# A change to a kernel

A Trainium2 kernel in Tile. Each change is traced through the code before it is run; then its result is given, and at the end why.

## The inputs

From the reference program:

~~~python
D_MODEL = 1024
BATCH = 1
SEQ = 2048
DEPTH = 1
D_MIX = D_MODEL
D_A = D_MIX // 2
D_B = D_MIX - D_A
CHUNK = 128
H_A = 4
HD_A = D_A // H_A
H_B = 4
HD_B = D_B // H_B
CONV_W = 31
D_FF = 4 * D_MODEL
IN_COLS = 2 * D_A + 2 * D_B
EPS = 1e-6
kernel_name = "hybrid_sgu_conformer_conv_block"
_drawn_inputs = setup_inputs
def setup_inputs(seed: int = 0) -> dict:
    key = jax.random.key(seed)
    ks = jax.random.split(key, 20)
    f32 = jnp.float32
    nrm = lambda k, shape, scale: jax.random.normal(k, shape, f32) * scale
    return {
        "x": jax.random.normal(ks[0], (BATCH, SEQ, D_MODEL), f32),
        "norm1_g": 1.0 + nrm(ks[1], (DEPTH, D_MODEL), 0.05),
        "w_in": nrm(ks[2], (DEPTH, D_MODEL, IN_COLS), D_MODEL ** -0.5),
        "sgu_ln_g": 1.0 + nrm(ks[3], (DEPTH, D_A), 0.05),
        "sgu_ln_b": nrm(ks[4], (DEPTH, D_A), 0.02),
        "sgu_w": nrm(ks[5], (DEPTH, H_A, CHUNK, CHUNK), CHUNK ** -0.5),
        "sgu_b": 1.0 + nrm(ks[6], (DEPTH, H_A, CHUNK), 0.1),
        "conv_w": nrm(ks[7], (DEPTH, CONV_W, D_B), CONV_W ** -0.5),
        "conv_b": nrm(ks[8], (DEPTH, D_B), 0.02),
        "conv_ln_g": 1.0 + nrm(ks[9], (DEPTH, D_B), 0.05),
        "conv_ln_b": nrm(ks[10], (DEPTH, D_B), 0.02),
        "w_out": nrm(ks[11], (DEPTH, D_MIX, D_MODEL), D_MIX ** -0.5),
        "norm2_g": 1.0 + nrm(ks[12], (DEPTH, D_MODEL), 0.05),
        "w_ff1": nrm(ks[13], (DEPTH, D_MODEL, D_FF), D_MODEL ** -0.5),
        "w_ff2": nrm(ks[14], (DEPTH, D_FF, D_MODEL), D_FF ** -0.5),
        "final_g": 1.0 + nrm(ks[15], (D_MODEL,), 0.05),
    }
def setup_inputs(seed=0):
    import zlib
    import numpy as np
    out = dict(_drawn_inputs(seed))
    spreads = {}
    factors = {'sgu_ln_g': 4.247,
     'sgu_ln_b': 24.792,
     'conv_b': 4.045,
     'conv_ln_b': 7.055,
     'conv_ln_g': 3.636,
     'sgu_b': 2.922}
    for name, (base, spread) in spreads.items():
        noise = np.random.default_rng([zlib.crc32(name.encode()), seed]).standard_normal(out[name].shape)
        drawn = base * np.exp(spread * noise) if base else spread * noise
        out[name] = __import__('jax').numpy.asarray(drawn.astype(out[name].dtype))
    for name, factor in factors.items():
        out[name] = (out[name] * factor).astype(out[name].dtype)
    return out
~~~

## The kernel

This version passes the check below.

~~~python
from contextlib import ExitStack
from itertools import chain
import concourse.bass as bass
import concourse.tile as tile
from concourse import mybir
from concourse.masks import make_identity
from concourse._compat import with_exitstack
F32 = mybir.dt.float32
F32R = mybir.dt.float32r
BF16 = mybir.dt.bfloat16
AF = mybir.ActivationFunctionType
ALU = mybir.AluOpType
P = 128
D = 1024
S = 2048
NB = 4
TB = 512
KD = D // P
NF = 32
TAPS = 31
HALO = TAPS - 1
EPS = 1e-6
V_G1, V_G2, V_LNG, V_LNB, V_CB, V_CG, V_CBE = 0, 8, 16, 20, 24, 28, 32
V_FG = 36
V_CW = 44
NV = V_CW + 4 * TAPS
SLOTS = 42
G_SLOTS = 7
T_SLOTS = 10
AHEAD = 3
LAG = 1.5
W2_PACE = (0.3, 0.2, 0.65, 0.5)
SLACK = 2.0
ORDER = (1, 5, 6, 2, 7, 3, 4)
ORDER2 = (1, 2, 5, 6, 7, 3, 4)
GPS_LEAD = [5.0]
class Clock:
    def __init__(self):
        self.time = 0.0
class Clocked:
    def __init__(self, engine, cost, clock=None):
        self.engine, self.cost, self.clock = engine, cost, clock or Clock()
    @property
    def time(self):
        return self.clock.time
    @time.setter
    def time(self, t):
        self.clock.time = t
    def __getattr__(self, name):
        op = getattr(self.engine, name)
        def call(out, *args, **kwargs):
            n = 1
            for d in out.shape[1:]:
                n *= d
            self.time += self.cost(n)
            return op(out, *args, **kwargs)
        return call
@with_exitstack
def hybrid_block_kernel(
    ctx: ExitStack,
    tc: tile.TileContext,
    x: bass.AP,
    xt: bass.AP,
    w_ct: bass.AP,
    w_v: bass.AP,
    w_o: bass.AP,
    w_1: bass.AP,
    w_2: bass.AP,
    sgu_wt: bass.AP,
    sgu_b: bass.AP,
    vecs: bass.AP,
    out: bass.AP,
):
    nc = tc.nc
    dve = Clocked(nc.vector, lambda n: 0.35 if n <= 128 else 0.17 + n / 960.0)
    dcv = Clocked(nc.vector, lambda n: 0.26 + n / 960.0, dve.clock)
    dsb = Clocked(nc.vector, lambda n: 0.22 + n / 512.0 if n <= 512 else n / 640.0, dve.clock)
    gps = Clocked(nc.gpsimd, lambda n: 0.35 + n / 488.0)
    pe = Clocked(nc.tensor, lambda n: 0.0135 + n / 2400.0)
    pe4 = Clocked(nc.tensor, lambda n: 0.0135 + n / 600.0, pe.clock)
    const = ctx.enter_context(tc.tile_pool(name="const", bufs=1))
    small = ctx.enter_context(tc.tile_pool(name="small", bufs=4))
    dram = ctx.enter_context(tc.tile_pool(name="dram", bufs=1, space=bass.MemoryType.DRAM))
    def pool(stack, name, bufs, psum=False):
        return stack.enter_context(tc.tile_pool(
            name=name, bufs=bufs, reuse_waits="tile",
            space=bass.MemoryType.PSUM if psum else bass.MemoryType.SB))
    slots = pool(ctx, "slots", SLOTS)
    gpool = pool(ctx, "gpool", G_SLOTS)
    t2 = pool(ctx, "t2", T_SLOTS)
    wsum = pool(ctx, "wsum", 6)
    banks = {}
    early = ctx.enter_context(ExitStack())
    banks["mm"] = pool(early, "ps_mm", 5, True)
    banks["cv"] = pool(early, "ps_cv", 1, True)
    banks["tp"] = pool(early, "ps_tp", 2, True)
    p_d = dram.tile([2, 4, P, 2, TB], F32, name="p_d")
    x1_d = dram.tile([NB, 4, P, 1024], F32, name="x1_d")
    f_d = [dram.tile([8, 4, P, 2, TB], F32, name=f"f_d{i}") for i in range(2)]
    w2_d = dram.tile([8, 7, 2, P, 2, 512], F32, name="w2_d")
    w1_d = dram.tile([2, 7, P, 2, 512], F32, name="w1_d")
    def slot(name, dtype=F32):
        return slots.tile([P, 1024], dtype, tag="s", name=name)
    def slot2(name):
        return slots.tile([P, 2, 512], F32R, tag="s", name=name)
    def tmp(name, dtype=F32):
        return t2.tile([P, 512], dtype, tag="tmp", name=name)
    def bank(kind, name):
        return banks[kind].tile([P, 512], F32, tag=kind, name=name)
    def mm_tile(name):
        return bank("mm", name)
    def tp_tile(name):
        return bank("tp", name)
    def tiny(name, n=4):
        return small.tile([P, n], F32, tag=f"{name}{n}", name=name)
    def act_pair(name):
        return slot(f"{name}_hi", F32R), slot(f"{name}_lo", F32R)
    def split(src, hi, lo):
        nc.scalar.copy(hi, src)
        rest(src, hi, lo)
    def rest(src, hi, lo):
        n = src.shape[1]
        for e in (gps, dsb):
            e.time = max(e.time, pe.time - 8.0)
        e = gps if gps.time < max(pe.time + GPS_LEAD[0], dsb.time - 2.0) else dsb
        e.tensor_tensor(lo, src, hi.bitcast(F32), op=ALU.subtract)
    def split2(src, name):
        o = slot2(name)
        split(src, o[:, 0, :], o[:, 1, :])
        return o
    def halves(pair):
        return [(pair[0][:, a * 512:a * 512 + 512], pair[1][:, a * 512:a * 512 + 512])
                for a in range(2)]
    def mm3(ps, lhs, rhs, start, stop):
        (lh, ll), (rh, rl) = lhs, rhs
        for n, (a, b) in enumerate(((lh, rh), (lh, rl), (ll, rh))):
            pe.matmul(ps, a, b, start=start and n == 0, stop=stop and n == 2,
                      skip_group_check=True)
    def blk(hl, k):
        sl = slice(k * P, k * P + P)
        return hl[0][:, sl], hl[1][:, sl]
    def col_ap(c):
        return w_ct[c].rearrange("p k c -> p (k c)")
    stage_weights = {
        "g": [col_ap(c) for j in range(4) for c in (12 + j, 8 + j)],
        "v": [w_v[kp].rearrange("p a c -> p (a c)") for kp in range(4)]
        + [col_ap(j) for j in range(4)],
        "o": [w_o[n, a] for n in range(4) for a in range(2)],
    }
    stream = [ap for stage in "vgvgvgovgooo" for ap in stage_weights[stage]]
    raws, loaded = [], []
    taken = [0]
    def load_w(n):
        while len(raws) < min(n, len(stream)):
            raw = slot("raw")
            nc.sync.dma_start(raw, stream[len(raws)])
            raws.append(raw)
    def prefetch(n):
        while len(loaded) < min(n, len(stream)):
            load_w(len(loaded) + 1)
            hi, lo = act_pair("w")
            split(raws[len(loaded)], hi, lo)
            loaded.append((hi, lo))
            load_w(len(loaded) + 1)
    def next_w(ahead=AHEAD):
        prefetch(taken[0] + 1 + ahead)
        taken[0] += 1
        return loaded[taken[0] - 1]
    vec = const.tile([P, NV], F32, name="vec")
    nc.sync.dma_start(vec, vecs)
    ident = const.tile([P, P], F32, name="ident")
    make_identity(nc, ident)
    ones = const.tile([P, P], F32, name="ones")
    nc.vector.memset(ones, 1.0)
    nhalf = const.tile([P, 1], F32, name="nhalf")
    nc.vector.memset(nhalf, -0.5)
    wt = const.tile([P, 4, P], F32, name="wt")
    cbias = const.tile([P, 4, P], F32, name="cbias")
    def v(off, j):
        return vec[:, off + j:off + j + 1]
    def rsqrt(dst, src, mul):
        n = dst.shape[1]
        ve = tiny("ve")
        dve.tensor_scalar(ve[:, :n], src, mul, EPS, op0=ALU.mult, op1=ALU.add)
        nc.gpsimd.tensor_tensor(dst, ve[:, :n], nhalf.to_broadcast([P, n]), op=ALU.pow)
    def centre(mv, rs):
        rsqrt(rs, mv[:, :, 1], 1.0)
        nb = tiny("nb")
        dve.scalar_tensor_tensor(nb, mv[:, :, 0], -1.0, rs, op0=ALU.mult, op1=ALU.mult)
        return nb
    waiting, chains, tails = [], [], []
    def conv_chain(j, g, dst):
        acc = bank("cv", "acc")
        c = None
        for k in range(TAPS):
            cw = V_CW + j * TAPS + k
            w = vec[:, cw:cw + 1]
            if k == 0:
                dcv.tensor_scalar(acc, g[:, 0:TB], w, v(V_CB, j), op0=ALU.mult, op1=ALU.add)
            else:
                if k == TAPS - 1:
                    c = tmp("c")
                dcv.scalar_tensor_tensor(
                    acc if c is None else c, g[:, k:k + TB], w, acc, op0=ALU.mult, op1=ALU.add)
            yield
        tails.append([dve.time + LAG, conv_tail(j, c, dst)])
    def conv_tail(j, c, dst):
        pt = tp_tile("ct")
        st = small.tile([P, 4, 6], F32, tag="st", name="st")
        mv = small.tile([P, 4, 2], F32, tag="mv", name="mv")
        rs = tiny("rs")
        for i in range(4):
            pe4.transpose(pt[:, i * P:(i + 1) * P], c[:, i * P:(i + 1) * P], ident)
        for i in range(4):
            dve.bn_stats(st[:, i, :], pt[:, i * P:(i + 1) * P])
        for i in range(4):
            dve.bn_aggr(mv[:, i, :], st[:, i, :])
        nb = centre(mv, rs)
        yield dve.time + 2 * LAG
        for i in range(4):
            nc.scalar.activation(
                c[:, i * P:(i + 1) * P], pt[:, i * P:(i + 1) * P], AF.Identity,
                scale=rs[:, i:i + 1], bias=nb[:, i:i + 1])
        yield dve.time + LAG
        pb = tp_tile("cb")
        for i in range(4):
            pe4.transpose(pb[:, i * P:(i + 1) * P], c[:, i * P:(i + 1) * P], ident)
        y = dst.place(4 + j, "y")
        nc.scalar.activation(y, pb, AF.Silu, scale=v(V_CG, j), bias=v(V_CBE, j))
        dst.done(4 + j)
        yield None
    def background():
        for t in list(tails):
            if pe.time >= t[0]:
                t[0] = next(t[1])
                if t[0] is None:
                    tails.remove(t)
        while dve.time < pe.time - SLACK:
            while len(chains) < 1 and waiting:
                chains.append(waiting.pop(0))
            if not chains:
                dve.time = max(dve.time, pe.time - SLACK)
                return
            ch = chains.pop(0)
            if next(ch, 0) != 0:
                chains.append(ch)
    class Parts:
        def __init__(self, b):
            self.b, self.at, self.pairs, self.ready = b, [None] * KD, [None] * 4, set()
        def claim(self, *pairs):
            for p in pairs:
                if self.pairs[p] is None:
                    self.pairs[p] = slot("part")
                    for a in range(2):
                        self.at[2 * p + a] = self.pairs[p][:, a * 512:a * 512 + 512]
        def place(self, k, name):
            if self.b < 2:
                self.claim(k // 2)
            else:
                self.at[k] = tmp(name)
            return self.at[k]
        def done(self, k):
            self.ready.add(k)
            if self.b >= 2:
                nc.sync.dma_start(p_d[self.b - 2, k // 2, :, k % 2, :], self.at[k])
        def reload(self):
            for p in range(4):
                while not {2 * p, 2 * p + 1} <= self.ready:
                    yield
                self.claim(p)
                nc.sync.dma_start(
                    self.pairs[p].rearrange("p (a t) -> p a t", a=2), p_d[self.b - 2, p])
                yield
    h = [[] for _ in range(NB)]
    parts = [Parts(b) for b in range(NB)]
    mix = [[] for _ in range(NB)]
    xr = [[] for _ in range(NB)]
    acc = [[] for _ in range(NB)]
    xt1 = [[] for _ in range(NB)]
    r2 = [const.tile([P, 4], F32, name=f"r2_{b}") for b in range(NB)]
    queue = []
    def tick(n=2):
        while n and queue:
            if next(queue[0], 0) == 0:
                queue.pop(0)
            else:
                n -= 1
        background()
    slow = []
    def stage_tick():
        put_off()
        if slow and next(slow[0], 0) == 0:
            slow.pop(0)
        tick()
    def drain(left=0):
        while len(queue) > left:
            if next(queue[0], 0) == 0:
                queue.pop(0)
            elif waiting or chains or tails:
                pe.time += 0.1
                background()
    def norm1(b, r):
        ss = tiny("ss")
        xin = []
        def load(i):
            xin.append(slot("xin"))
            nc.sync.dma_start(xin[i], x[(4 * b + i) * P:(4 * b + i + 1) * P, :])
        load(0)
        for i in range(4):
            if i < 3:
                load(i + 1)
            yield
            junk = t2.tile([P, 1024], BF16, tag="tmp", name="junk")
            nc.scalar.activation(junk, xin[i], AF.Square, accum_out=ss[:, i:i + 1])
        rsqrt(r, ss, 1.0 / D)
    def spread(r, ps):
        dg = tmp("dg")
        n = r.shape[1]
        dsb.tensor_tensor(
            dg.rearrange("p (n t) -> p n t", t=P)[:, :n, :],
            ident.unsqueeze(1).to_broadcast([P, n, P]),
            r.unsqueeze(2).to_broadcast([P, n, P]), op=ALU.mult)
        yield
        pe4.matmul(ps, ones, dg[:, :n * P], start=True, stop=True)
    def make_h(b, h):
        r = tiny("r1")
        yield from norm1(b, r)
        yield
        ps = tp_tile("rbc")
        yield from spread(r, ps)
        hf = []
        def load(k):
            hf.append(tmp("hf"))
            nc.sync.dma_start(hf[k], xt[b, k // 2, :, k % 2, :])
        load(0)
        for k in range(KD):
            if k < KD - 1:
                load(k + 1)
            yield
            if k % 2 == 0:
                pair = halves(act_pair("h"))
            dve.scalar_tensor_tensor(
                hf[k], hf[k], v(V_G1, k), ps, op0=ALU.mult, op1=ALU.mult)
            split(hf[k], *pair[k % 2])
            h.append(pair[k % 2])
    def split_mix(src, mix):
        pair = None
        for k in range(KD):
            if k % 2 == 0:
                pair = halves(act_pair("m"))
            while k not in src.ready:
                yield
            split(src.at[k], *pair[k % 2])
            mix.append(pair[k % 2])
            yield
    def load_resid(b, kp):
        t = slot("xr")
        nc.sync.dma_start(t, xt[b, kp].rearrange("p a t -> p (a t)"))
        xt1[b].append(t)
        xr[b] += [t[:, 0:512], t[:, 512:1024]]
    def load_resids(b):
        for kp in range(4):
            load_resid(b, kp)
            yield
    def square_add(acc, src, last=False):
        sq = tmp("sq")[:, :src.shape[1]]
        nc.scalar.activation(sq, src, AF.Square)
        if not acc or last:
            acc.append(sq)
        else:
            gps.tensor_tensor(acc[0], acc[0], sq, op=ALU.add)
    def feature_sums(acc, n):
        pc = tp_tile("ssum")
        for i in range(n):
            for k, sq in enumerate(acc):
                pe4.matmul(pc[:, i:i + 1], sq[:, i * P:(i + 1) * P], ones[:, 0:1],
                           start=k == 0, stop=k == len(acc) - 1)
        return pc[:, :n]
    def columns(h, name):
        w = next_w()
        ps = mm_tile(name)
        for k in range(KD):
            mm3(ps, blk(w, k), h[k], k == 0, k == KD - 1)
        return ps
    halo = [None] * 4
    def stage_g(b, h, dst, late, r_rows=None):
        if b < 2:
            dst.claim(2, 3)
        for j in range(4):
            pg = columns(h, "pg")
            sg = tmp("sg")
            if r_rows is None:
                nc.scalar.activation(sg, pg, AF.Sigmoid)
            else:
                dve.tensor_tensor(sg, pg, r_rows, op=ALU.mult)
                nc.scalar.activation(sg, sg, AF.Sigmoid)
                nc.gpsimd.tensor_tensor(sg, sg, r_rows, op=ALU.mult)
            if late:
                late.pop()()
            stage_tick()
            pv = columns(h, "pv")
            g = gpool.tile([P, HALO + TB], F32, tag="g", name="g")
            if b == 0:
                nc.gpsimd.memset(g[:, :HALO], 0.0)
            else:
                nc.gpsimd.tensor_copy(g[:, :HALO], halo[j])
            dve.tensor_tensor(g[:, HALO:], pv, sg, op=ALU.mult)
            if b < NB - 1:
                halo[j] = small.tile([P, HALO], F32, tag="halo", name="halo", bufs=5)
                nc.gpsimd.tensor_copy(halo[j], g[:, TB:])
            waiting.append(conv_chain(j, g, dst))
            stage_tick()
    def stage_v(b, h, dst, r=None):
        ps = [mm_tile("pvv") for _ in range(4)]
        for kp in range(4):
            w = halves(next_w())
            for i in range(4):
                for a in range(2):
                    k = 2 * kp + a
                    mm3(ps[i], blk(h[k], i), w[a], k == 0, k == KD - 1)
            stage_tick()
        mv = small.tile([P, 4, 2], F32, tag="mv", name="vmv")
        rs = tiny("rs")
        gv = []
        for i in range(4):
            gv.append(tmp("gv"))
            nc.scalar.activation(
                gv[i], ps[i], AF.Gelu, scale=1.0 if r is None else r[:, i:i + 1])
            st = small.tile([P, 6], F32, tag="vst", name="vst")
            dve.bn_stats(st, gv[i])
            dve.bn_aggr(mv[:, i, :], st)
        nb = centre(mv, rs)
        r_rows = None
        if r is not None:
            pr = tp_tile("rbc")
            for _ in spread(r, pr):
                pass
            r_rows = slot("r_rows")[:, :512]
            dve.tensor_copy(r_rows, pr)
        def gate(j, u):
            pm = tp_tile("sgu")
            for i in range(4):
                pe4.matmul(
                    pm[:, i * P:(i + 1) * P], gv[i][:, j * P:(j + 1) * P], wt[:, j, :],
                    start=True, stop=True)
            pm3 = pm.rearrange("p (c t) -> p c t", t=P)
            dve.scalar_tensor_tensor(
                pm3, pm3, v(V_LNG, j), cbias[:, j:j + 1, :].to_broadcast([P, 4, P]),
                op0=ALU.mult, op1=ALU.add)
            dve.tensor_tensor(u, pm, u, op=ALU.mult)
            dst.done(j)
        late = []
        for j in range(4):
            pu = columns(h, "pu")
            u = dst.place(j, "u")
            if r_rows is not None:
                dve.tensor_tensor(u, pu, r_rows, op=ALU.mult)
            nc.scalar.activation(u, pu if r_rows is None else u, AF.Gelu)
            if j == 0:
                for i in range(4):
                    nc.scalar.activation(
                        gv[i], gv[i], AF.Identity, scale=rs[:, i:i + 1], bias=nb[:, i:i + 1])
            else:
                gate(*late.pop())
            late.append((j, u))
            stage_tick()
        return [lambda: gate(*late.pop())], r_rows
    due = []
    def later(n, f):
        due.append([n, f])
    def beat():
        put_off()
        background()
    def put_off():
        now = []
        for d in due:
            d[0] -= 1
            if d[0] <= 0:
                now.append(d)
        for d in now:
            due.remove(d)
            d[1]()
    def w_hi():
        load_w(len(loaded) + 1)
        hi, lo = act_pair("w")
        nc.scalar.copy(hi, raws[len(loaded)])
        loaded.append((hi, lo))
    def w_lo(n):
        rest(raws[n], *loaded[n])
    def row_scale(b):
        r = r2[b]
        def spread_out():
            ps = tp_tile("rbc")
            g = spread(r, ps)
            next(g)
            def product():
                next(g, 0)
                later(1, lambda: nc.scalar.copy(r_rows[b // 2][:, b % 2, :], ps))
            later(1, product)
        def sums():
            ps = feature_sums(acc[b], 4)
            later(1, lambda: rsqrt(r, ps, 1.0 / D))
            later(3, spread_out)
        return sums
    r_rows = {}
    def stage_o(b, at):
        if b % 2 == 0:
            r_rows[b // 2] = slot("rr").rearrange("p (a t) -> p a t", a=2)
        def evict(d, ps):
            def square():
                square_add(acc[b], xr[b][d], d == KD - 1)
                if d == KD - 1:
                    later(2, row_scale(b))
            def go():
                dve.tensor_tensor(xr[b][d], ps, xr[b][d], op=ALU.add)
                later(1, square)
                if d % 2:
                    later(1, lambda: nc.sync.dma_start(x1_d[b, d // 2], xt1[b][d // 2]))
                at(d)
            return go
        first = taken[0]
        for d in range(KD):
            taken[0] += 1
            ps = mm_tile("po")
            for half in range(2):
                while len(loaded) <= first + d:
                    w_hi()
                    w_lo(len(loaded) - 1)
                w = loaded[first + d]
                for k in range(4 * half, 4 * half + 4):
                    mm3(ps, blk(w, (0, 4, 1, 5, 2, 6, 3, 7)[k]), mix[b][k], k == 0, k == KD - 1)
                n = first + d + 2
                if half == 0:
                    load_w(min(n + 2, first + KD))
                    while len(loaded) <= min(n, first + KD - 1):
                        later(2, lambda k=len(loaded): w_lo(k))
                        w_hi()
                beat()
                if half:
                    later(1, evict(d, ps))
                at((d, half))
    xk = []
    for kp in range(4):
        load_w(min(kp + 1, 2))
        xk.append(slot("xk"))
        nc.sync.dma_start(xk[kp], xt[0, kp].rearrange("p a t -> p (a t)"))
    r0 = tiny("r1")
    stats = norm1(0, r0)
    next(stats)
    nc.sync.dma_start(wt, sgu_wt.rearrange("h s t -> s h t"))
    nc.sync.dma_start(cbias, sgu_b.unsqueeze(0).to_broadcast([P, 4, P]))
    nc.gpsimd.affine_select(
        out=wt, in_=wt, pattern=[[0, 4], [1, P]], compare_op=ALU.is_ge, fill=0.0,
        base=0, channel_multiplier=-1)
    for kp in range(4):
        prefetch(kp + 1)
        for a, hl in enumerate(halves(act_pair("h"))):
            xa = xk[kp][:, a * 512:a * 512 + 512]
            g1 = v(V_G1, 2 * kp + a)
            nc.scalar.activation(hl[0], xa, AF.Copy, scale=g1)
            dve.scalar_tensor_tensor(
                hl[1], xa, g1, hl[0].bitcast(F32), op0=ALU.mult, op1=ALU.subtract)
            h[0].append(hl)
    queue.append(stats)
    def make_cbias():
        for j in range(4):
            ps = tp_tile("rowsum")
            pe4.matmul(ps[:, :P], ones, wt[:, j, :], start=True, stop=True)
            dve.scalar_tensor_tensor(
                cbias[:, j, :], ps[:, :P], v(V_LNB, j), cbias[:, j, :], op0=ALU.mult, op1=ALU.add)
            yield
    def first_units():
        for m in range(2):
            raw = [slot("wraw"), slot("wraw")]
            for a in range(2):
                nc.sync.dma_start(raw[a], w_1[m, a])
            (r11, r12), (r21, r22) = [(t[:, :512], t[:, 512:]) for t in raw]
            s1, s2 = [wsum.tile([P, 512], F32, tag="ws", name="ws") for _ in range(2)]
            for i in ORDER:
                yield
                out, x, y, op = {
                    5: (s1, r21, r22, ALU.add), 6: (s2, s1, r11, ALU.subtract),
                    7: (r21, r21, r11, ALU.subtract), 3: (s1, r12, s2, ALU.subtract),
                }.get(i, [{1: r11, 2: r12, 4: r22}.get(i), None, None, None])
                if op is not None:
                    gps.tensor_tensor(out, x, y, op=op)
                o = split2(out, "w1o")
                nc.sync.dma_start(w1_d[m, i - 1], o.bitcast(F32))
    queue.append(make_cbias())
    late, rows0 = stage_v(0, h[0], parts[0], r0)
    queue.append(make_h(1, h[1]))
    stage_g(0, h[0], parts[0], late, rows0)
    drain()
    late, _ = stage_v(1, h[1], parts[1])
    queue.append(make_h(2, h[2]))
    slow.append(first_units())
    stage_g(1, h[1], parts[1], late)
    drain()
    late, _ = stage_v(2, h[2], parts[2])
    queue.append(split_mix(parts[0], mix[0]))
    queue.append(load_resids(0))
    stage_g(2, h[2], parts[2], late)
    drain()
    queue.append(make_h(3, h[3]))
    with tc.manual_schedule():
        stage_o(0, lambda d: tick(1))
    drain()
    late, _ = stage_v(3, h[3], parts[3])
    queue.append(split_mix(parts[1], mix[1]))
    queue.append(load_resids(1))
    stage_g(3, h[3], parts[3], late)
    drain()
    BANK = {1: ("y", True), 2: ("x", True), 5: ("z", True), 6: ("y", False), 7: ("y", False),
            3: ("z", False), 4: ("y", False)}
    INTO = {1: (0, 0), 2: (0, 0), 5: (1, 1), 6: (0, 1), 7: (1, 1), 3: (0, 1), 4: (1, 0)}
    class Pipe:
        def __init__(self, items, name, post=None):
            self.items, self.name, self.post = list(items), name, post
            self.at, self.src, self.ops = [0] * 5, {}, {}
        def run(self, *upto):
            for s, n in zip(range(4, -1, -1), upto):
                while self.at[s] < min(n, len(self.items)):
                    self.one(s)
        def one(self, s):
            if s and self.at[s - 1] <= self.at[s]:
                self.one(s - 1)
            self.step(s, self.at[s])
            self.at[s] += 1
        def step(self, s, n):
            key, load, make = self.items[n]
            if s == 0:
                load()
            elif make is None:
                pass
            elif s == 1:
                self.src[key] = make()
            elif s == 2:
                self.ops[key] = slot2(self.name)
                nc.scalar.copy(self.ops[key][:, 0, :], self.src[key])
            elif s == 3:
                o = self.ops[key]
                rest(self.src.pop(key), o[:, 0, :], o[:, 1, :])
            elif self.post:
                self.post(key, self.ops.pop(key))
        def upto(self, n):
            for s in range(5):
                while self.at[s] < min(n, len(self.items)):
                    self.one(s)
        def get(self, key):
            n = next(n for n in range(len(self.items)) if self.items[n][0] == key)
            self.upto(n + 1)
            return self.ops.pop(key, None)
    def order_of(units):
        return ORDER if len(units) == 1 else ORDER2
    def left(src, units, tag):
        raw, sums = {}, {}
        def loader(m):
            def load():
                raw[m] = [slot("wraw"), slot("wraw")]
                for a in range(2):
                    nc.sync.dma_start(raw[m][a], src[m, a])
            return load
        def maker(m, i):
            def make():
                (r11, r12), (r21, r22) = [(t[:, :512], t[:, 512:]) for t in raw[m]]
                if i in (5, 6):
                    sums[m, i] = wsum.tile([P, 512], F32, tag="ws", name="ws")
                out, x, y, op = {
                    5: (sums.get((m, 5)), r21, r22, ALU.add),
                    6: (sums.get((m, 6)), sums.get((m, 5)), r11, ALU.subtract),
                    7: (r21, *((r11, r21) if tag == "w2" else (r21, r11)), ALU.subtract),
                    3: (sums.get((m, 5)), r12, sums.get((m, 6)), ALU.subtract)}.get(i, [None] * 4)
                if out is None:
                    return {1: r11, 2: r12, 4: r22}[i]
                dsb.tensor_tensor(out, x, y, op=op)
                return out
            return make
        for i in order_of(units):
            for m in units:
                yield (tag, m, i), loader(m) if i == 1 else lambda: None, maker(m, i)
    def stored(units, tag):
        for i in order_of(units):
            for m in units:
                yield (tag, m, i), lambda key=(tag, m, i): fetch(key), None
    def fetch(key):
        wst.ops[key] = slot2("w1o")
        nc.sync.dma_start(wst.ops[key].bitcast(F32), w1_d[key[1], key[2] - 1])
    def product(i, m, bks, w, rhs):
        kind, first = BANK[i]
        if first:
            bks[m, kind] = mm_tile("p" + kind)
        ps = bks[m, kind]
        for j in range(4):
            mm3(ps, [w[:, n, j * P:(j + 1) * P] for n in range(2)],
                [rhs[j][:, n, :] for n in range(2)], first and j == 0, j == 3)
        return ps
    def multiply(tag, groups, pair, out, at):
        bks, rhs, n = {}, hops[pair], 0
        for units in groups:
            for i in order_of(units):
                for m in units:
                    w = wst.get((tag, m, i))
                    out(m, i, product(i, m, bks, w, rhs[i]))
                    used[0] += 1
                    u = used[0]
                    lag = (3, 4, 5, 7) if n > 16 else (2, 3, 4, 6)
                    beat()
                    wst.run(u, *(min(u + k, 112 * (pair + 1)) for k in lag))
                    beside()
                    at(n)
                    n += 1
    UNITS = [[0, 1], *([m] for m in range(2, 14)), [14, 15]]
    used = [0]
    wst = Pipe(chain(*[(left(w_1, u, tag) if u[0] else stored(u, tag))
                     for tag in ("u0", "u1") for u in UNITS]), "w1o")
    def store_w2(key, o):
        nc.scalar.dma_start(w2_d[key[1] // 2, key[2] - 1, key[1] % 2], o.bitcast(F32))
    w2st = Pipe(chain(*[left(w_2, [m], "w2") for m in range(16)]), "w2p", store_w2)
    pace = {"w2": 0.0, "done": 0.0}
    def beside(n=1):
        if pace["w2"]:
            pace["done"] += pace["w2"]
            k = int(pace["done"])
            w2st.run(k - 1, k, k + 1, k + 1, k + 2)
        tick(n)
    hops = [{i: [None] * 4 for i in ORDER} for _ in range(2)]
    def hop(pair, i, j):
        b = 2 * pair
        x11, x12 = xr[b][2 * j], xr[b + 1][2 * j] if i > 2 else None
        x21, x22 = xr[b][2 * j + 1], xr[b + 1][2 * j + 1] if i > 2 else None
        g1, g2 = v(V_G2, 2 * j), v(V_G2, 2 * j + 1)
        src = {1: x11, 2: x21, 5: x11, 6: x11, 7: x12, 3: x22, 4: x11}[i]
        def scaled():
            x, g = {1: (x11, g1), 2: (x21, g2), 7: (x22, g2)}[i]
            nc.scalar.activation(x, x, AF.Copy, scale=g)
        def combine():
            if i == 4:
                dsb.tensor_tensor(x11, x21, x11, op=ALU.subtract)
            else:
                x, g, y = {5: (x12, g1, x11), 6: (x22, g2, x11), 7: (x12, g1, x22)}[i]
                dsb.scalar_tensor_tensor(src, x, g, y, op0=ALU.mult, op1=ALU.subtract)
        def high():
            hops[pair][i][j] = slot2("hop")
            nc.scalar.copy(hops[pair][i][j][:, 0, :], src)
        def low():
            o = hops[pair][i][j]
            rest(src, o[:, 0, :], o[:, 1, :])
        steps = {1: [scaled], 2: [scaled], 7: [scaled, combine], 3: []}.get(i, [combine])
        for n, f in enumerate([*steps, high, low]):
            later(n + 1, f)
    def first_at(pair):
        def at(d):
            if isinstance(d, tuple):
                n = 2 * d[0] + d[1]
                if n < 8:
                    hop(pair, 1 + n % 2, n // 2)
                if n > 8:
                    wst.run(*[used[0]] * 4, used[0] + (n - 7) * 5 // 8)
                beside()
            else:
                hop(pair, 6 if d % 2 else 5, d // 2)
        return at
    REST = [(i, j) for i in ORDER2[4:] for j in range(4)]
    def rest_at(pair, n):
        for q, (i, j) in enumerate(REST):
            if q * 3 // 4 == n:
                hop(pair, i, j)
    def up_out(pair):
        kept = {}
        def out(m, i, ps):
            blk_ = INTO[i]
            r = r_rows[pair][:, blk_[1], :]
            def copy():
                kept[m, blk_] = tmp("c")
                nc.scalar.copy(kept[m, blk_], ps)
            def finish():
                if i == 4:
                    src, c = ps, tmp("c")
                else:
                    c = kept.pop((m, blk_))
                    src = c if i == 7 else ps
                    dve.tensor_tensor(src, ps, c, op=ALU.add)
                (dsb if i == 7 else dve).scalar_tensor_tensor(
                    c, src, 0.0, r, op0=ALU.max, op1=ALU.mult)
                later(1, lambda: nc.scalar.activation(c, c, AF.Square))
                later(2, lambda: nc.scalar.dma_start(
                    f_d[pair][m // 2, 2 * blk_[0] + blk_[1], :, m % 2, :], c))
            later(1, copy if i in (1, 5, 6) else finish)
        return out
    def reopen_banks(phase, **count):
        early.close()
        st = ctx.enter_context(ExitStack())
        for kind, n in count.items():
            banks[kind] = pool(st, f"ps_{kind}_{phase}", n, True)
        return st
    def reload(b):
        p = parts[b]
        g = p.reload()
        def load(n):
            while p.pairs[n] is None:
                next(g)
                if p.pairs[n] is None:
                    yield
        yield from load(0)
        yield
        yield from load(1)
        yield
        for k in range(KD):
            if k % 2 == 0:
                pair = halves(act_pair("m"))
                yield from load(min(k // 2 + 2, 3))
            nc.scalar.copy(pair[k % 2][0], p.at[k])
            later(1, lambda k=k, hl=pair[k % 2]: rest(p.at[k], *hl))
            mix[b].append(pair[k % 2])
            yield
    def at_up0(n):
        rest_at(0, n)
        pace["w2"] = W2_PACE[0] if 14 <= n < 98 else 0.0
        n -= 98
        if n == 3:
            queue.append(reload(2))
        if n in (6, 8, 10):
            load_w(len(raws) + 1)
        if n in (9, 11):
            w_hi()
            later(1, lambda k=len(loaded) - 1: w_lo(k))
        if 9 <= n < 13:
            load_resid(2, n - 9)
    GPS_LEAD[0] = 1.5
    def at_o2(d):
        if d == (0, 0):
            queue.append(reload(3))
            pace["w2"] = W2_PACE[1]
        if isinstance(d, tuple):
            beside()
            n = 2 * d[0] + d[1]
            if 8 <= n < 12:
                load_resid(3, n - 8)
    with tc.manual_schedule():
        stage_o(1, first_at(0))
        multiply("u0", UNITS, 0, up_out(0), at_up0)
        stage_o(2, at_o2)
        pace["w2"] = 0.0
        w2st.run(*[w2st.at[2]] * 5)
        stage_o(3, first_at(1))
    dn = {"x": [[] for _ in range(NB)]}
    def load_x1(b, kp):
        x = slot("x1")
        nc.sync.dma_start(x, x1_d[b, kp])
        dn["x"][b] += [x[:, 0:512], x[:, 512:1024]]
    DOWN = (1, 5, 6, 3, 7, 2, 4)
    STEPS = ([(1, j) for j in range(4)] + [(5, j) for j in range(3)] + [(6, j) for j in range(4)]
             + [(3, j) for j in range(3)] + [(5, 3)] + [(7, j) for j in range(4)] + [(3, 3)]
             + [(2, j) for j in range(4)] + [(4, j) for j in range(4)])
    LAST = {(0, 0): 2, (1, 1): 7, (0, 1): 3, (1, 0): 4}
    def right(b, i, j):
        (b11, b12), (b21, b22) = b
        def sub(out, x, y):
            dsb.tensor_tensor(out, x, y, op=ALU.subtract)
        if i == 5:
            sub(b11, b12, b11)
        elif i == 6:
            sub(b11, b22, b11)
        elif i == 7:
            sub(b12, b22, b12)
        elif i == 4:
            sub(b11, b21, b11)
        return {1: b11, 2: b21, 5: b11, 6: b11, 7: b12, 3: b22, 4: b11}[i]
    def f_ops(pair, n, ops, w2):
        fr = {}
        for i in (0, 1, 3, 2):
            fr[i] = slot("fraw")
            nc.sync.dma_start(fr[i], f_d[pair][n, i].rearrange("p m t -> p (m t)"))
        b = [[fr[0], fr[1]], [fr[2], fr[3]]]
        for i in DOWN:
            w2[i] = []
            for m in range(2):
                if pair == 0:
                    w2st.get(("w2", 2 * n + m, i))
                w2[i].append(slot2("w2o"))
                nc.sync.dma_start(w2[i][m].bitcast(F32), w2_d[n, i - 1, m])
            ops[i] = act_pair("fo")
            split(right(b, i, 0), *ops[i])
            yield
    fops, w2s = [{} for _ in range(16)], [{} for _ in range(16)]
    gens = chain(*[f_ops(n // 8, n % 8, fops[n], w2s[n]) for n in range(16)])
    def finish(b, acc):
        for _ in range(4):
            yield
        r = tiny("r1")
        rsqrt(r, feature_sums(acc, 4), 1.0 / D)
        yield
        ps = tp_tile("rbc3")
        yield from spread(r, ps)
        x = dn["x"][b]
        for k in range(KD):
            yield
            dve.scalar_tensor_tensor(x[k], x[k], v(V_FG, k), ps, op0=ALU.mult, op1=ALU.mult)
            if k % 2:
                for a in range(2):
                    nc.sync.dma_start(out[b, k // 2, :, a, :], x[k - 1 + a])
    def down_chunk(pair, n, after):
        ops, w2 = fops[8 * pair + n], w2s[8 * pair + n]
        bks = {}
        accs = down_accs[pair]
        done = [0, 0]
        for i, j in STEPS:
            bank_, first = BANK[i]
            a, t = INTO[i]
            if first:
                bks[bank_, j] = mm_tile("py")
            ps = bks[bank_, j]
            for m in range(2):
                hl = [o[:, m * 512:m * 512 + 512] for o in ops[i]]
                mm3(ps, [w2[i][m][:, k, j * P:(j + 1) * P] for k in range(2)], hl,
                    first and m == 0, m == 1)
            x = dn["x"][2 * pair + t][2 * j + a]
            dve.tensor_tensor(x, ps, x, op=ALU.add)
            if n == 7 and LAST[a, t] == i:
                done[t] += 1
                square_add(accs[t], x, done[t] == 8)
                if done[t] == 8:
                    queue.append(finish(2 * pair + t, accs[t]))
            if j == 3:
                after(n, i)
                beside(2)
            elif j == 1:
                beside(0)
            else:
                tick(1)
    down_accs = [[[], []], [[], []]]
    def at_up1(n):
        rest_at(1, n)
        pace["w2"] = W2_PACE[2] if 14 <= n < 98 else 0.0
        n -= 98
        if n >= 2 and n % 2 == 0:
            for k in range(n - 2, n):
                if k < 8:
                    load_x1(k % 2, k // 2)
        if n >= 8 and n % 2 == 0:
            next(gens)
    with tc.manual_schedule():
        multiply("u1", UNITS, 1, up_out(1), at_up1)
        while due:
            beat()
    reopen_banks("d", mm=7, tp=1)
    pace["w2"] = W2_PACE[3]
    def after_down(pair):
        def after(n, i):
            next(gens, 0)
            if n == 7 and pair == 0:
                for k in range(8):
                    if k * 7 // 8 == DOWN.index(i):
                        load_x1(2 + k % 2, k // 2)
        return after
    for pair in range(2):
        for n in range(8):
            down_chunk(pair, n, after_down(pair))
    drain()
_INS = ["x", "xt", "w_ct", "w_v", "w_o", "w_1", "w_2", "sgu_wt", "sgu_b", "vecs"]
def kernel(x, norm1_g, w_in, sgu_ln_g, sgu_ln_b, sgu_w, sgu_b, conv_w, conv_b,
           conv_ln_g, conv_ln_b, w_out, norm2_g, w_ff1, w_ff2, final_g):
    import numpy as np
    import concourse.bacc as bacc
    from concourse.bass_utils import run_bass_kernel_spmd
    def c(a):
        return np.ascontiguousarray(a)
    xs = np.asarray(x)[0]
    wi, wo = np.asarray(w_in)[0], np.asarray(w_out)[0]
    w1, w2 = np.asarray(w_ff1)[0], np.asarray(w_ff2)[0]
    def cols(a):
        return np.asarray(a)[0].reshape(-1, P).T
    cw = np.asarray(conv_w)[0].reshape(TAPS, 4, P).transpose(2, 1, 0).reshape(P, 4 * TAPS)
    arrays = {
        "x": c(xs),
        "xt": c(xs.reshape(NB, TB, 4, 2, P).transpose(0, 2, 4, 3, 1)),
        "w_ct": c(wi.reshape(KD, P, 16, P).transpose(2, 1, 0, 3)),
        "w_v": c(wi[:, 512:1024].reshape(4, 2, P, 512).transpose(0, 2, 1, 3)),
        "w_o": c(wo.reshape(4, 2, P, 4, 2, P).transpose(3, 4, 2, 1, 0, 5).reshape(4, 2, P, 1024)),
        "w_1": c(w1.reshape(4, 2, P, 16, 2, P).transpose(3, 4, 2, 1, 0, 5).reshape(16, 2, P, 1024)),
        "w_2": c(w2.reshape(16, 2, P, 4, 2, P).transpose(0, 4, 2, 1, 3, 5).reshape(16, 2, P, 1024)),
        "sgu_wt": c(np.asarray(sgu_w)[0].transpose(0, 2, 1)),
        "sgu_b": c(np.asarray(sgu_b)[0]),
        "vecs": c(np.concatenate(
            [cols(a) for a in (norm1_g, norm2_g, sgu_ln_g, sgu_ln_b, conv_b, conv_ln_g, conv_ln_b)]
            + [np.asarray(final_g).reshape(-1, P).T, cw], axis=1)),
    }
    nc = bacc.Bacc("TRN2", target_bir_lowering=False, num_devices=1,
                   dynamic_dma_scratch_size=1024)
    args, ins = [], {}
    for name in _INS:
        a = arrays[name]
        ins[f"in_{name}"] = a
        args.append(nc.dram_tensor(f"in_{name}", a.shape, mybir.dt.from_np(a.dtype), kind="ExternalInput").ap())
    o = nc.dram_tensor("out_0", (NB, 4, P, 2, TB), F32, kind="ExternalOutput").ap()
    with tile.TileContext(nc, schedule_with_timeline_sim=True) as tc:
        hybrid_block_kernel(tc, *args, o)
    r = run_bass_kernel_spmd(nc, [ins], core_ids=[0])
    y = r.results[0]["out_0"].transpose(0, 4, 1, 3, 2)
    return c(y).reshape(1, S, D)
~~~

## The check

Each version is built for the chip and then run in the instruction-level simulator with its race detector on. The run must end, and the outputs must be finite and agree with the reference within bounds. A version can fail by a data race, a semaphore race, a deadlock, NaN or inf, wrong values, a read of memory that it has not written, or a refusal by the build. The simulator fills memory that was never written with NaN and refuses most reads of bytes that still belong to an earlier tile. Tile gives a tile its slot at its first write; tiles of one tag take their slots in the order in which the code first writes them, while other ready work may be reordered; a deadlock over slots is found when the kernel is built.

## Change 1, to the kernel above

~~~diff
--- before.py
+++ after.py
@@ -27,10 +27,13 @@
 SLOTS = 42
 G_SLOTS = 7
 T_SLOTS = 10
+W_SUMS = 4
 AHEAD = 3
-LAG = 1.5
+LAG = 3.0
+MM_BANKS = 4
 W2_PACE = (0.3, 0.2, 0.65, 0.5)
 SLACK = 2.0
+BEHIND = 12.0
 ORDER = (1, 5, 6, 2, 7, 3, 4)
 ORDER2 = (1, 2, 5, 6, 7, 3, 4)
 GPS_LEAD = [5.0]
@@ -73,9 +76,9 @@
 ):
     nc = tc.nc
     dve = Clocked(nc.vector, lambda n: 0.35 if n <= 128 else 0.17 + n / 960.0)
-    dcv = Clocked(nc.vector, lambda n: 0.26 + n / 960.0, dve.clock)
+    dcv = Clocked(nc.vector, lambda n: 0.15 + n / 960.0, dve.clock)
     dsb = Clocked(nc.vector, lambda n: 0.22 + n / 512.0 if n <= 512 else n / 640.0, dve.clock)
-    gps = Clocked(nc.gpsimd, lambda n: 0.35 + n / 488.0)
+    gps = Clocked(nc.gpsimd, lambda n: 0.35 + n / 488.0 if n > 8 else 1.1)
     pe = Clocked(nc.tensor, lambda n: 0.0135 + n / 2400.0)
     pe4 = Clocked(nc.tensor, lambda n: 0.0135 + n / 600.0, pe.clock)
     const = ctx.enter_context(tc.tile_pool(name="const", bufs=1))
@@ -88,12 +91,12 @@
     slots = pool(ctx, "slots", SLOTS)
     gpool = pool(ctx, "gpool", G_SLOTS)
     t2 = pool(ctx, "t2", T_SLOTS)
-    wsum = pool(ctx, "wsum", 6)
+    wsum = pool(ctx, "wsum", W_SUMS)
     banks = {}
     early = ctx.enter_context(ExitStack())
-    banks["mm"] = pool(early, "ps_mm", 5, True)
-    banks["cv"] = pool(early, "ps_cv", 1, True)
-    banks["tp"] = pool(early, "ps_tp", 2, True)
+    banks["mm"] = pool(early, "ps_mm", MM_BANKS, True)
+    banks["cv"] = pool(early, "ps_cv", 2, True)
+    banks["tp"] = pool(early, "ps_tp", 6 - MM_BANKS, True)
     p_d = dram.tile([2, 4, P, 2, TB], F32, name="p_d")
     x1_d = dram.tile([NB, 4, P, 1024], F32, name="x1_d")
     f_d = [dram.tile([8, 4, P, 2, TB], F32, name=f"f_d{i}") for i in range(2)]
@@ -182,7 +185,7 @@
         n = dst.shape[1]
         ve = tiny("ve")
         dve.tensor_scalar(ve[:, :n], src, mul, EPS, op0=ALU.mult, op1=ALU.add)
-        nc.gpsimd.tensor_tensor(dst, ve[:, :n], nhalf.to_broadcast([P, n]), op=ALU.pow)
+        gps.tensor_tensor(dst, ve[:, :n], nhalf.to_broadcast([P, n]), op=ALU.pow)
     def centre(mv, rs):
         rsqrt(rs, mv[:, :, 1], 1.0)
         nb = tiny("nb")
@@ -208,23 +211,30 @@
         pt = tp_tile("ct")
         st = small.tile([P, 4, 6], F32, tag="st", name="st")
         mv = small.tile([P, 4, 2], F32, tag="mv", name="mv")
-        rs = tiny("rs")
+        rs, ve = tiny("rs"), tiny("ve")
         for i in range(4):
             pe4.transpose(pt[:, i * P:(i + 1) * P], c[:, i * P:(i + 1) * P], ident)
+        yield pe.time + 1.0
         for i in range(4):
             dve.bn_stats(st[:, i, :], pt[:, i * P:(i + 1) * P])
         for i in range(4):
             dve.bn_aggr(mv[:, i, :], st[:, i, :])
-        nb = centre(mv, rs)
-        yield dve.time + 2 * LAG
+        dve.tensor_scalar(ve, mv[:, :, 1], 1.0, EPS, op0=ALU.mult, op1=ALU.add)
+        yield dve.time + LAG
+        gps.tensor_tensor(rs, ve, nhalf.to_broadcast([P, 4]), op=ALU.pow)
+        yield pe.time + 1.0
+        nb = tiny("nb")
+        dve.scalar_tensor_tensor(nb, mv[:, :, 0], -1.0, rs, op0=ALU.mult, op1=ALU.mult)
+        yield dve.time + LAG
         for i in range(4):
             nc.scalar.activation(
                 c[:, i * P:(i + 1) * P], pt[:, i * P:(i + 1) * P], AF.Identity,
                 scale=rs[:, i:i + 1], bias=nb[:, i:i + 1])
-        yield dve.time + LAG
+        yield pe.time + LAG
         pb = tp_tile("cb")
         for i in range(4):
             pe4.transpose(pb[:, i * P:(i + 1) * P], c[:, i * P:(i + 1) * P], ident)
+        yield pe.time + 1.0
         y = dst.place(4 + j, "y")
         nc.scalar.activation(y, pb, AF.Silu, scale=v(V_CG, j), bias=v(V_CBE, j))
         dst.done(4 + j)
@@ -236,7 +246,7 @@
                 if t[0] is None:
                     tails.remove(t)
         while dve.time < pe.time - SLACK:
-            while len(chains) < 1 and waiting:
+            while len(chains) < 2 and waiting:
                 chains.append(waiting.pop(0))
             if not chains:
                 dve.time = max(dve.time, pe.time - SLACK)
@@ -466,8 +476,8 @@
             stage_tick()
         return [lambda: gate(*late.pop())], r_rows
     due = []
-    def later(n, f):
-        due.append([n, f])
+    def later(n, f, first=False):
+        due.append([n, f, first])
     def beat():
         put_off()
         background()
@@ -477,7 +487,7 @@
             d[0] -= 1
             if d[0] <= 0:
                 now.append(d)
-        for d in now:
+        for d in sorted(now, key=lambda d: not d[2]):
             due.remove(d)
             d[1]()
     def w_hi():
@@ -495,20 +505,18 @@
             next(g)
             def product():
                 next(g, 0)
-                later(1, lambda: nc.scalar.copy(r_rows[b // 2][:, b % 2, :], ps))
+                later(1, lambda: nc.scalar.copy(r_rows[:, b % 2, :], ps))
             later(1, product)
         def sums():
             ps = feature_sums(acc[b], 4)
             later(1, lambda: rsqrt(r, ps, 1.0 / D))
             later(3, spread_out)
         return sums
-    r_rows = {}
+    r_rows = const.tile([P, 2, TB], F32, name="r_rows")
     def stage_o(b, at):
-        if b % 2 == 0:
-            r_rows[b // 2] = slot("rr").rearrange("p (a t) -> p a t", a=2)
         def evict(d, ps):
             def square():
-                square_add(acc[b], xr[b][d], d == KD - 1)
+                square_add(acc[b], xr[b][d])
                 if d == KD - 1:
                     later(2, row_scale(b))
             def go():
@@ -533,7 +541,7 @@
                 if half == 0:
                     load_w(min(n + 2, first + KD))
                     while len(loaded) <= min(n, first + KD - 1):
-                        later(2, lambda k=len(loaded): w_lo(k))
+                        later(1, lambda k=len(loaded): w_lo(k))
                         w_hi()
                 beat()
                 if half:
@@ -602,6 +610,7 @@
     stage_g(2, h[2], parts[2], late)
     drain()
     queue.append(make_h(3, h[3]))
+    dve.time += BEHIND
     with tc.manual_schedule():
         stage_o(0, lambda d: tick(1))
     drain()
@@ -769,7 +778,6 @@
         kept = {}
         def out(m, i, ps):
             blk_ = INTO[i]
-            r = r_rows[pair][:, blk_[1], :]
             def copy():
                 kept[m, blk_] = tmp("c")
                 nc.scalar.copy(kept[m, blk_], ps)
@@ -781,11 +789,11 @@
                     src = c if i == 7 else ps
                     dve.tensor_tensor(src, ps, c, op=ALU.add)
                 (dsb if i == 7 else dve).scalar_tensor_tensor(
-                    c, src, 0.0, r, op0=ALU.max, op1=ALU.mult)
+                    c, src, 0.0, r_rows[:, blk_[1], :], op0=ALU.max, op1=ALU.mult)
                 later(1, lambda: nc.scalar.activation(c, c, AF.Square))
                 later(2, lambda: nc.scalar.dma_start(
                     f_d[pair][m // 2, 2 * blk_[0] + blk_[1], :, m % 2, :], c))
-            later(1, copy if i in (1, 5, 6) else finish)
+            later(1, copy if i in (1, 5, 6) else finish, True)
         return out
     def reopen_banks(phase, **count):
         early.close()
@@ -836,12 +844,15 @@
             n = 2 * d[0] + d[1]
             if 8 <= n < 12:
                 load_resid(3, n - 8)
+    dve.time += BEHIND
     with tc.manual_schedule():
         stage_o(1, first_at(0))
         multiply("u0", UNITS, 0, up_out(0), at_up0)
         stage_o(2, at_o2)
         pace["w2"] = 0.0
-        w2st.run(*[w2st.at[2]] * 5)
+        k = w2st.at[2]
+        w2st.run(k - 1, *[k] * 4)
+        later(3, lambda: w2st.run(*[k] * 5))
         stage_o(3, first_at(1))
     dn = {"x": [[] for _ in range(NB)]}
     def load_x1(b, kp):
~~~

### Trace

1. The hunks in order:
- Constants: `W_SUMS = 4`, `LAG` 3.0, `MM_BANKS = 4`, `BEHIND`. The `dcv` and `gps` cost models change.
- Pools: `wsum` (tag "ws") goes from 6 to 4, "mm" from 5 to 4, "cv" from 1 to 2, and "tp" stays at 6 - 4 = 2.
- `rsqrt` uses the clocked `gps`. `conv_tail` is cut into more yields, with `ve`, `rs` and `nb` tiles. Two chains may be open.
- `later` takes `first`, and `put_off` sorts on it.
- `r_rows` becomes one const tile `[P, 2, TB]`. `square_add` loses its `last` argument in `stage_o`.
- `w_lo` comes one beat earlier in `stage_o`. `dve.time += BEHIND` is added twice.
- `up_out` reads `r_rows` directly and defers with `True`. The w2 flush before `stage_o(3)` is split by `later(3, ...)`.

2. PSUM space: 4 + 2 + 2 = 8 banks of 2 KiB. The Trainium skill's PSUM page gives 8 per partition, so the pools fit.

3. Are four "mm" banks enough? `stage_v` opens four `pvv`, whose Gelu reads are emitted before `pu`, so they free. In `multiply` with units [0,1], y0 and y1 are open from n=0,1 to n=12,13. x0 and x1 come at n=2,3, and their `finish` is emitted at beats 3 and 4. z0 at n=4 and z1 at n=5 follow those, so at most four are live. This closes.

4. Two chains against "cv" 2: each holds one `acc`, ending at its tap 30. A third chain starts only after one is removed, so the two banks hold. In `conv_tail`, `ve` is `[P,4]` and `mv[:, :, 1]` is four columns; the `pow` on `gps` has SBUF operands only. Legal.

5. `square_add(acc[b], xr[b][d])` leaves a single entry in `acc[b]`; `feature_sums` loops over its length, so the sum is still complete.

6. Does `first=True` put a read of `r_rows` ahead of its write? Count beats from the end of `stage_o(1)`: `evict(7)` is queued after the last beat, so `go` is at beat 1, `square` at 2, `sums` at 4, `spread_out` at 7 (`later(3, ...)`), `product` at 8, and the copy into `r_rows[:, 1, :]` at 9. In `multiply` the product at n is followed by beat n+1. ORDER2 over [0,1] puts i=7, m=0 at n=8, so its `finish` is also at beat 9. It reads `r_rows[:, blk_[1], :]` with `INTO[7] = (1, 1)`, half 1. The sort key `not d[2]` runs `finish` before the copy. For pair 0, half 1 has no earlier writer: `row_scale(0)` wrote half 0 only. Previously the list order ran the copy first. So this is a read of unwritten bytes, if the build gets as far as a run.

7. "ws" with 4 slots: who holds them? `left` makes `wsum.tile` for i=5 and i=6 of each unit. Both are held until i=3, which writes s5 from s6, and until that item's `nc.scalar.copy` and `rest`. Both `wst` and `w2st` draw from this tag. `first_units` takes 2 per unit, so with 4 slots its two units fit.

8. In `multiply("u0", ...)`, UNITS[0] = [0, 1] goes to `stored` (`u[0]` is 0) and takes no "ws". Units [2] to [13] take 2 each. The last, [14, 15], goes to `left` with ORDER2: items 98,99 are i=1; 100,101 i=2; 102,103 i=5; 104,105 i=6; 106,107 i=7; 108,109 i=3. It therefore writes four "ws" tiles (items 102 to 105) before item 108 can release any.

9. Where does `w2st` stand then? `at_up0` sets `pace["w2"]` to 0.3 for 14 <= n < 98, and `beside` runs before `at(n)`, so it accumulates at n = 15 to 98: 84 times, about 25.2, k = 25. `w2st.run(24, 25, 26, 26, 27)` zips with stages 4, 3, 2, 1, 0, so stage 1 has made items 0 to 25. With ORDER (1, 5, 6, 2, 7, 3, 4), item 25 = 3*7 + 4 is i=7 of unit m=3. Its s5 and s6 exist, while item 26 (i=3, their last user) has not been emitted.

10. Does w2 move on before item 105? At n=98, `at_up0` sets the pace to 0, so from n=99 `beside` leaves w2 alone. It resumes only in `stage_o(2, at_o2)`, after this `multiply` returns. So m=3 keeps two "ws" slots to the end of u0.

11. When are items 102 to 105 made? For n > 16 the lags are (3, 4, 5, 7), so stage 1 reaches used + 5. Item 102 is made at used = 98 (n=97), 103 at n=98, 104 at n=99, 105 at n=100. Unit 13's item 96 passed `rest` once used + 3 >= 97, at n=93, so its two tiles can be released. At n=99, two slots are w2's and two are s5 of m=14 and m=15. Item 104 needs a fifth. The total demand is 2 + 4 = 6, the old constant exactly.

12. Can some reordering free one? s5 of m=14 is read by item 104 itself and written by item 108. w2's pair is released by item 26. Tiles of one tag are first written in code order, and this block is under `tc.manual_schedule()`. Item 104's subtract on VectorE stands before item 26's subtract on VectorE, and the Trainium skill's TensorE page calls the VectorE queue strict FIFO. Item 104 waits for a release that lies behind it on its own engine. That is a cycle.

13. Remaining places. For the split flush, `run(k - 1, *[k] * 4)` leaves only stage 4 of one item, finished three beats later inside `stage_o(3)`; its DMA store precedes the later fetches in the code. `w_lo` one beat earlier still follows `w_hi`, since it is fired at the following `beat()` after `w_hi` has run. `BEHIND` alters only the emission pacing.

14. Weighing: step 6 predicts a read of unwritten `r_rows` in the run, and it would show only once a simulation starts. Step 11 needs six "ws" slots of four, with the release behind the waiter on the same engine, on every schedule of that manual block. Slot deadlocks are found at the build, so that comes first. The forecast is a deadlock over the `wsum` slots near n=99 of the first up-projection.

Verdict before the run: it deadlocks (chance of passing: 3 in 100).

### Result

The version deadlocked.

~~~text
DeadlockException: Deadlock detected!
Tile ws_6791 (needed by I-6792, InstTensorTensor from kernel.py::59) is waiting for a slot of tag 'ws' (without tag= or offset=, a tile's tag is its name) of pool 'wsum' (bufs=4); all of that tag's slots are held by ws_6551, ws_6621, ws_6743, ws_6765.
Tile pz_6833 (needed by I-6834, InstMatmult from kernel.py::59) is waiting for a slot of tag 'mm' of pool 'ps_mm' (bufs=4); all of that tag's slots are held by px_6793, px_6813, py_6745, py_6772.
If the tiles on a line above must be live at the same time, raise bufs= for their tag or give some of them another tag.
  line 1007, in kernel: with tile.TileContext(nc, schedule_with_timeline_sim=True) as tc:
~~~

## Trying a fix

Steps 9 to 12 found it: ws_6791 is item 104's tile; likely ws_6551 and ws_6621 are w2's parked pair, ws_6743 and ws_6765 items 102 and 103. `W2_PACE` must park w2 between pairs, in u1 too. Step 6's late `r_rows` copy needs `first` also.

~~~diff
--- before.py
+++ after.py
@@ -32,5 +32,5 @@
 LAG = 3.0
 MM_BANKS = 4
-W2_PACE = (0.3, 0.2, 0.65, 0.5)
+W2_PACE = (0.34, 0.2, 0.63, 0.5)
 SLACK = 2.0
 BEHIND = 12.0
@@ -506,5 +506,5 @@
             def product():
                 next(g, 0)
-                later(1, lambda: nc.scalar.copy(r_rows[:, b % 2, :], ps))
+                later(1, lambda: nc.scalar.copy(r_rows[:, b % 2, :], ps), True)
             later(1, product)
         def sums():
~~~

In u0, 84 times 0.34 gives k = 28, and in u1 28.56 + 3.2 + 52.92 gives k = 84. Both are multiples of 7, so w2 holds no "ws" tile when units 14 and 15 take four. The stable sort puts the copy before the `finish` queued later. The altered pace shifts the demand on the 42 slots, but the freed "rr" slot leaves room. The unreached down phase is the main risk. Chance of passing: 77 in 100.

The patched version passed the check.

The run confirms that w2 parked at 28 and 84 leaves four "ws" tiles enough; the patched version was not run on a chip. The patch removes the shortage only as long as the paces park w2 where it holds no "ws" tile, and it gives up two of the old pace numbers. "`W2_PACE` must park" is too strong: by step 11's count `W_SUMS = 6` would also end the shortage, if its 4 KiB per partition is found elsewhere. No run tested the `r_rows` hunk alone; its need rests on step 6's count of beats.

## Why change 1 failed

Tiles of one tag that must be live together need as many `bufs`, or some of them need another tag, as the message itself says; a paused stream's tiles count until it has resumed and used them for the last time. Before the change `pool(ctx, "wsum", 6)` covered both streams, wherever the pace stopped w2.

The second rule concerns step 6's fault, which the failed build did not reach: Tile orders a read after a write only if the code emits the write first. The list order of `put_off`, without the sort on `first`, kept the `r_rows` copy ahead of `finish`.

On a chip. The build stops while the instructions are being ordered, so no program exists and nothing reaches a chip.

The trace in hindsight. Steps 8 to 12 decided it and hold.

Step 7 is false in one point: "Both are held until i=3, which writes s5 from s6, and until that item's `nc.scalar.copy` and `rest`". Only s5 lasts that long; s6 is last read by the i=3 subtract. Step 13's "`BEHIND` alters only the emission pacing" is too narrow: `dsb` shares the clock that `BEHIND` advances, and `rest` compares `dsb.time` when it picks GpSimd or VectorE, so it can also move a subtract between engines.

Step 6's fault was never run by itself, but its beats recount: copy and `finish` both fall on beat 9. In the patched version both carry `first`, and the stable sort leaves the copy, queued a beat earlier, in front. Step 3's answer that four "mm" banks are enough holds: the patched version passes with `MM_BANKS = 4`. The message's second line follows from its first, since the `finish` that frees px_6793 stands behind I-6792 on VectorE.

To carry over. When a change cuts a pool's `bufs`, count the tiles that must be live at once at the busiest point over every stream that shares the tag, including tiles that a paused stream has yet to use for the last time. The same count is due when a change moves the point at which a stream pauses.
